# A change to a kernel

A Trainium2 kernel in raw Bass. Each change is traced through the code before it is run; then its result is given, and at the end why.

## The inputs

From the reference program:

~~~python
D_MODEL = 1024
BATCH = 1
SEQ = 256
DEPTH = 2
CHUNK = 64
Q_BLOCK = 128
HEAD_DIM = 64
N_HEADS_TOTAL = D_MODEL // HEAD_DIM
N_HEADS_B = N_HEADS_TOTAL // 4
N_HEADS_A = (N_HEADS_TOTAL - N_HEADS_B) // 2
N_HEADS_C = N_HEADS_TOTAL - N_HEADS_A - N_HEADS_B
DIFF_QK_DIM = HEAD_DIM // 2
DIFF_V_DIM = HEAD_DIM
WIDTH_A = N_HEADS_A * HEAD_DIM
WIDTH_B = N_HEADS_B * DIFF_V_DIM
WIDTH_C = N_HEADS_C * HEAD_DIM
B_QK_WIDTH = N_HEADS_B * 2 * DIFF_QK_DIM
D_MIX = WIDTH_A + WIDTH_B + WIDTH_C
IN_COLS = 3 * WIDTH_A + 2 * B_QK_WIDTH + WIDTH_B + 3 * WIDTH_C
LEFT_CHUNKS = 8
BAND = (LEFT_CHUNKS + 1) * CHUNK
REL_CLIP = 128
D_FF = 2816
NORM_EPS = 1e-6
NEG_INF = -1e30
FFN_RESIDUAL_WEIGHT = 0.5
MEM_LEN = 256
NSA_HEADS = 8
NSA_GROUPS = 2
NSA_HEAD_DIM = 64
CMP_BLOCK = 32
CMP_STRIDE = 16
CMP_HIDDEN = 4 * NSA_HEAD_DIM
SEL_BLOCK = 64
N_SEL = 16
WINDOW = 512
NSA_QBLOCK = 64
FORCE_SCORE = 1e4
GLA_HEADS = 4
GLA_HEAD_DK = 64
GLA_HEAD_DV = 128
GLA_RANK = 16
GLA_TAU = 16.0
def setup_inputs(seed=0):
    out = dict(first_inputs(seed))
    for name, value in second_inputs(seed + 1).items():
        if name != "x":
            out[name + "_2"] = value
    return out
def setup_inputs(seed=0):
    import zlib
    import numpy as np
    out = dict(_drawn_inputs(seed))
    spreads = {}
    factors = {'diff_lambda_q1': 3.687,
     'diff_lambda_k1': 8.0,
     'mem_2': 2.956,
     'ln_mix_2': 8.0,
     'b_merge_2': 8.0,
     'nsa_q_norm_2': 8.0,
     'nsa_k_norm_2': 8.0,
     'cmp_pe_2': 30.772,
     'gla_b_gate_2': 8.0,
     'gla_norm_2': 8.0,
     'mem_norm_2': 8.0,
     'mem_w_kv_2': 2.824,
     'mem_q_norm_2': 8.0,
     'mem_k_norm_2': 8.0,
     'ln_mlp_2': 5.934}
    for name, (base, spread) in spreads.items():
        noise = np.random.default_rng([zlib.crc32(name.encode()), seed]).standard_normal(out[name].shape)
        drawn = base * np.exp(spread * noise) if base else spread * noise
        out[name] = jnp.asarray(drawn.astype(out[name].dtype))
    for name, factor in factors.items():
        out[name] = (out[name] * factor).astype(out[name].dtype)
    return out
~~~

## The kernel

This version passes the check below. Parts that the changes do not touch are left out, as marked.

~~~python
import math
from collections import Counter
from contextlib import ExitStack
from dataclasses import dataclass
from typing import Any
import numpy as np
import concourse.bass as bass
from concourse import mybir
F32 = mybir.dt.float32
F32R = mybir.dt.float32r
BF16 = mybir.dt.bfloat16
I32 = mybir.dt.int32
# ... lines 13 to 15 left out
P = 128
S = 256
MT = S // P
D = 1024
KD = D // P
L = 2
# ... lines 22 to 28 left out
D_FF = 2816
FFN_STRIPS = D_FF // 256
# ... lines 31 to 33 left out
OUT_ORDER = (3, 4, 5, 6, 7, 0, 1, 2)
FFN_PIECES = FFN_STRIPS * 6
# ... lines 36 to 39 left out
PIECES = L * (PIECES1 + PIECES2)
# ... lines 41 to 62 left out
def mix1_order():
    pieces = [("strip", i, j) for i in range(COLS1 // 512) for j in range(4)]
    pieces += [("rows", i, kt) for i, kt in enumerate(OUT_ORDER[:-4])]
    pieces += [("half", m, i) for m in range(MT) for i in range(4)]
    order = []
    for piece in pieces:
        if piece == ("half", 1, 3):
            order.append(("turn",))
        order.append(piece)
        if piece == ("strip", 0, 3):
            order.append(("take", 0))
        for step in MIX1_STEPS.get(piece, "").split():
            what, at = step.split(":")
            if what in ("take", "norm"):
                order.append((what, int(at)))
            elif what == "qk":
                order.append((what, KINDS[at]))
            else:
                order.append((what, KINDS[at[0]], int(at[1])))
    return order
# ... lines 83 to 116 left out
def mix2_order():
    order, merges, work = [], 0, mix2_work()
    for i, name in enumerate(STRIPS2):
        behind = work[(name, merges) if name == "merge" else name]
        merges += name == "merge"
        for j in range(4):
            order.append(("strip", i, j))
            if j == 3:
                order.append(("take", i))
            order += behind[j]
    for b in BRANCHES:
        for i, steps in enumerate(work["rows", b]):
            order.append(("rows", b, i))
            if b == 2 and i < 3:
                order.append(("gate", BRANCHES[i]))
            if i == 3:
                order += [("branch", b, m) for m in range(MT)]
            order += steps
    order.append(("last_branch",))
    return order
def mix2_pieces():
    steps = [step for step in mix2_order() if step[0] in ("strip", "rows")]
    return {step: i for i, step in enumerate(steps)}
@dataclass
class Memory:
    nc: Any
    T: dict
    raw: Any
    hi: Any
    lo: Any
    x: Any
    h_hi: Any
    h_lo: Any
    y_hi: Any
    y_lo: Any
    big: Any
    memkv: Any
    soft: Any
    qT: Any
    kT: Any
    consts: Any
    special: Any
    extra: Any
    small: Any
    psum: Any
def f32(a):
# ... lines 163 to 168 stand in the diff
    "hi", "lo", "used", "rows", "quarter",
    "x_in0", "x_in1", "ident", "const", "rot", "pre1", "pre2", "par", "mem_in", "masks", "angles", "stored", "w1_0", "w1_1",
    "xt", "xhi", "xlo",
    "ss", "var", "guess", "rstd",
    "silu", "prod", "turned", "yhi", "ylo",
    "f", "fss", "fguess", "x",
    "z0", "z1", "z2", "z3", "z4", "z5",
    "qkt", "qk", "score", "mn", "exp", "prob", "pturn", "pt", "o", "rowtile",
    "lsub", "logw",
    "lamp", "lame", "ob_read", "ob_sq", "ob", "obt", "y1hi", "y1lo",
    "z_nk", "z_mk", "z_mv", "z_nq", "z_mq", "z_gr", "z_z3", "z_gqk", "z_gv", "z_cmp", "z_merge",
    "gains", "mkey", "nsq", "rotated",
    "doubled", "wt", "wsum", "hidden",
    "cpe", "cdve", "cact", "gclip", "gexp",
    "cmin", "cshift", "cexp", "cprob", "cturn", "cpt",
    "glt", "glow", "gate", "gabs", "gsig", "gsum", "diff", "decay", "eb", "gread", "go", "og",
    "gscaled", "gt",
    "y2hi", "y2lo", "sigmoid", "branch", "merged",
    "cells", "zeros",
    "act", "dve",
)
def memory(nc, T, stack):
    def sb(name, shape, dtype=F32):
        return stack.enter_context(nc.sbuf_tensor(name, list(shape), dtype))
    with nc.sbuf_tensor("raw", [P, RING, PIECE], F32) as raw:
        pass
    lo = sb("lo", [P, RING, PIECE], F32R)
    return Memory(
        nc=nc, T=T, raw=raw, lo=lo,
        hi=sb("hi", [P, RING_HI, PIECE], F32R),
        x=sb("x", [P, MT, D]),
        h_hi=sb("h_hi", [P, KD, S], F32R),
        h_lo=sb("h_lo", [P, KD, S], F32R),
        y_hi=sb("y_hi", [P, 12, S], F32R),
        y_lo=sb("y_lo", [P, 12, S], F32R),
# ... lines 204 to 212 left out
        psum=stack.enter_context(nc.psum_tensor("psum", [P, 8, 512], F32)),
    )
class Views:
    def __init__(self, M):
# ... lines 217 to 242 left out
        self.pre1 = special[:, 3328:3376].rearrange("p (l i k) -> p l i k", l=L, i=3)
        self.pre2 = special[:, 5600:5648].rearrange("p (l i k) -> p l i k", l=L, i=3)
# ... lines 245 to 341 left out
def sp_program(M, V, sem, landed):
    sp, T = M.nc.sync, M.T
    n = Counter()
    def piece():
# ... lines 346 to 350 left out
        used = slice(0, 2 * half_width(c))
# ... lines 352 to 366 left out
    def second_mixer(layer):
        if layer == 0:
            sp.wait_ge(sem["xlo"], 8 * 3 * L)
            load(V.masks_flat, T["masks"], "masks")
        else:
            sp.wait_ge(sem["x"], 4 * (3 * L + 2 * layer - 1))
# ... lines 373 to 387 left out
        sp.wait_ge(sem["cells"], 1)
        for m in range(MT):
            load(V.pos_i[:, m:m + 1], T["positions"].rearrange("b (p o) -> p (b o)", o=1)[m * P:m * P + P, :], "rot")
        ends = T["positions"].rearrange("b (n t) -> (b n) t", t=16)
        for g in range(2):
            sp.dma_start(V.pos_i[16 * g:16 * g + 15, 2:3], ends[1:16, 15:16],
                         allow_slow_non_contiguous=True).then_inc(sem["rot"], 16)
        load(V.inv_freq, T["consts"][:, 976:984], "rot")
    for layer in range(L):
        if layer == 0:
            first_stage()
        else:
            for _ in range(8):
                piece()
        first_mixer(layer)
        while n["piece"] < layer * PIECES1 + PIECES1 - FFN_PIECES + 8:
            piece()
        if layer == L - 1:
            second_mixer(0)
        while n["piece"] < (layer + 1) * PIECES1:
            piece()
    for layer in range(L):
        while n["piece"] < L * PIECES1 + layer * PIECES2 + 8:
            piece()
        for kv in range(2):
            if kv:
                sp.wait_ge(sem["z_nk"], layer + 1)
            for i, target in enumerate(V.w1[kv]):
                piece()
                sp.dma_start(target, T["w1"][layer, kv, i]).then_inc(sem[f"w1_{kv}"], 16)
        while n["piece"] < L * PIECES1 + (layer + 1) * PIECES2 - 8 * MLP_STRIPS + 8:
            piece()
        if layer + 1 < L:
# ... lines 421 to 429 stand in the diff
    return WIDTH_Z3 if z3 <= at < z3 + 4 else PIECE // 2
def in_mixer(c):
    block, at = divmod(c, PIECES1) if c < L * PIECES1 else divmod(c - L * PIECES1, PIECES2)
    if c < L * PIECES1:
        return FFN_PIECES + 6 <= at < PIECES1 - FFN_PIECES - 4
    return 8 <= at < PIECES2 - 8 * MLP_STRIPS - 4
def pool_program(M, sem):
    pool = M.nc.gpsimd
    quarters = 0
    for c in range(PIECES):
        slot, slot_hi = c % RING, c % RING_HI
        pool.wait_ge(sem["hi"], c + 1)
        parts = 4 if in_mixer(c) else 1
        if parts == 4:
            pool.wait_ge(sem["lo"], c)
        for i in range(parts):
            whole = 2 * half_width(c)
            w = slice(i * whole // parts, (i + 1) * whole // parts)
            t = pool.tensor_tensor(M.lo[:, slot, w], M.raw[:, slot, w], f32(M.hi[:, slot_hi, w]), ALU.subtract)
            if i == parts - 1:
                t.then_inc(sem["lo"], 1)
            elif c < L * PIECES1:
                t.then_inc(sem["quarter"], 1)
                quarters += 1
                pool.wait_ge(sem["quarter"], quarters)
def pe_program(M, V, sem):
    pe, psum, hi, lo = M.nc.tensor, M.psum, M.hi, M.lo
    h_hi, h_lo, y_hi, y_lo, soft, qT, kT = M.h_hi, M.h_lo, M.y_hi, M.y_lo, M.soft, M.qT, M.kT
    n = Counter()
    free = {0: None, 1: None, "turned": None, "out": None}
    def nxt(name, k=1):
        n[name] += k
        return n[name]
# ... lines 463 to 469 left out
    def strip_piece(c, j, a_hi, a_lo, bank, feats=None):
# ... lines 471 to 475 left out
        for i in range(2):
            k = 2 * j + i
            for m in range(MT):
                w = slice(i * cols, i * cols + cols)
                t = product(psum[:, bank + m, 0:cols], a_hi[:, k, m * P:m * P + P], a_lo[:, k, m * P:m * P + P],
                            hi[:, slot_hi, w], lo[:, slot, w], k == 0, k == KD - 1)
        t.then_inc(sem["used"], 1)
    def rows_tile(c, m, kt, a_hi, a_lo, banks, start, stop):
        slot, slot_hi = c % RING, c % RING_HI
        for i in range(2):
            w = slice(i * 512, i * 512 + 512)
            t = product(psum[:, banks[m] + i, :], a_hi[:, kt, m * P:m * P + P], a_lo[:, kt, m * P:m * P + P],
                        hi[:, slot_hi, w], lo[:, slot, w], start, stop)
        return t
    def rows(c, kt, a_hi, a_lo, banks, start, stop=False, second=lambda: None):
        pe.wait_ge(sem["lo"], c + 1)
        for m in range(MT):
            if m:
                second()
            t = rows_tile(c, m, kt, a_hi, a_lo, banks, start, stop)
            if stop and m == 0:
                t.then_inc(sem["rows"], 1)
        t.then_inc(sem["used"], 1)
    def half_rows(c, m, kt, a_hi, a_lo, banks, stop):
        if m == 0:
            pe.wait_ge(sem["lo"], c + 1)
        t = rows_tile(c, m, kt, a_hi, a_lo, banks, False, stop)
        if m:
            t.then_inc(sem["used"], 1)
        elif stop:
            t.then_inc(sem["f"], 1)
    def last_rows(c, kts, a_hi, a_lo, banks, turn, ylo={}):
        for m in range(MT):
# ... lines 509 to 516 stand in the diff
        for pair in pairs:
            if ready == "x_in":
                pe.wait_ge(sem[f"x_in{m}"], 16)
            elif ready and pair % 2 == 0:
                pe.wait_ge(sem[ready], until + 2 * m + pair // 2 + 1)
            if m:
                pe.wait_ge(sem["xlo"], 8 * f + pair + 1)
            for i in range(2):
                k = 2 * pair + i
                t = pe.transpose(psum[:, banks[pair], i * P:i * P + P], src[:, m, k * P:k * P + P], V.ident)
            t.then_inc(sem["xt"], 1)
    def enter(src, banks, ready, until, c, tile_piece, pair_of):
        f = n["feats"]
        for m in range(MT):
            for j in range(4):
                pe.wait_ge(sem["lo"], c + j + 1)
                pe.wait_ge(sem["xlo"], 8 * f + 4 * m + pair_of(j) + 1)
                t = tile_piece(c + j, m, j)
                if m:
                    t.then_inc(sem["used"], 1)
                elif j > 1:
                    turned_tile(src, 1, range(2 * j - 4, 2 * j - 2), banks, ready, until)
        n["feats"] += 1
    def strip_tile(c, m, j):
        slot, slot_hi = c % RING, c % RING_HI
        for i in range(2):
            k, w = 2 * j + i, slice(i * 512, i * 512 + 512)
            t = product(psum[:, m, :], h_hi[:, k, m * P:m * P + P], h_lo[:, k, m * P:m * P + P],
                        hi[:, slot_hi, w], lo[:, slot, w], k == 0, k == KD - 1)
        return t
    def turn_x(banks):
        stage = n["stage"]
        turned_tile(M.x, 0, range(4), banks, "x" if stage else "x_in", 4 * (stage - 1))
    def enter_stage(c, banks):
        stage = n["stage"]
        n["stage"] += 1
        enter(M.x, banks, "x" if stage else "x_in", 4 * (stage - 1), c, strip_tile, lambda j: j)
    def first_stage(banks):
        n["stage"] += 1
        pe.wait_ge(sem["zeros"], 1)
        for _ in range(8):
            pe.matmul(psum[:, OUT, 0:P], M.big[:, 0:P], M.big[:, 0:P], start=True, stop=True)
        pe.wait_ge(sem["ident"], 16)
        for m in range(MT):
            turned_tile(M.x, m, range(4), banks, "x_in", 0)
        for j in range(4):
            pe.wait_ge(sem["lo"], j + 1)
            for m in range(MT):
                pe.wait_ge(sem["xlo"], 4 * m + j + 1)
                t = strip_tile(j, m, j)
            t.then_inc(sem["used"], 1)
        n["feats"] += 1
    def feed_forward(c, strips, gated, n0, turn_next):
        kts = 2 if gated else 4
        def project(c, s):
            second = s == n0 + 1
            if not second:
                pe.wait_ge(sem["prod"], s - (s == n0 + 2))
# ... lines 575 to 581 stand in the diff
        project(c, n0 + 1)
        c += 4
        for s in range(n0 + 2, n0 + strips):
            project(c, s)
            down(c + 4, s - 2)
            c += 4 + kts
        if not gated:
# ... lines 589 to 596 stand in the diff
            slot = i % 2
            wait_free(slot)
            for k in range(count):
                for m in range(MT):
                    t = pe.transpose(psum[:, SCORE[slot], k * S + m * P:k * S + m * P + P],
                                     src[:, m, col + k * P:col + k * P + P], V.ident)
            t.then_inc(sem["qkt"], 1)
            free[slot] = ("qk", nxt("qk"))
    def turn_blocks(slot, cols):
        pe.wait_ge(sem["prob"], nxt("prob"))
        wait_free("turned")
        for i, col in enumerate(cols):
            t = pe.transpose(psum[:, TURNED, i * P:i * P + P], soft[:, slot, 0, col:col + P], V.ident)
        t.then_inc(sem["pturn"], 1)
        free["turned"] = ("pt", nxt("taken"))
    def causal_outs(first, v, col, start, at=(0, 1, 2)):
        for i in range(2):
            pe.wait_ge(sem["pt"], nxt("pt"))
        for block, toks in ((0, slice(0, P)), (1, slice(P, S)), (2, slice(P, S))):
            for g in range(2):
                t = pe.matmul(psum[64 * g:64 * g + 64, OUT, col + toks.start:col + toks.stop], v[g][:, block // 2, :],
                              soft[:, (first + g) % 2, 1, at[block] * P:at[block] * P + P], start=start and block < 2,
                              stop=block != 1, skip_group_check=True)
                if block == 2:
                    t.then_inc(sem["o"], 1)
    def pair_of_scores(first, blocks):
        wait_free(first)
        wait_free(1 - first)
        for i, (cols, weights, moving) in enumerate(blocks):
            for g in range(2):
                half = slice(64 * g, 64 * g + 64)
                t = pe.matmul(psum[:, SCORE[(first + g) % 2], cols], weights[half], moving[half], start=True, stop=True)
                if i == len(blocks) - 1:
                    t.then_inc(sem["score"], 1)
    def causal_scores(first, q, k, ready):
        pe.wait_ge(sem["qk"], ready)
        pair_of_scores(first, ((slice(0, P), q[:, 0:P], k[:, 0:P]), (slice(P, P + S), q[:, P:S], k)))
        for g in range(2):
            free[(first + g) % 2] = ("mn", nxt("mn", 2))
    def mix1(layer, c0, turn_next):
        turned_qk = {}
        def diff_score(u):
# ... lines 639 to 643 left out
            for j in range(2):
                r = slice(32 * (2 * (h % 2) + j), 32 * (2 * (h % 2) + j) + 32)
# ... lines 646 to 659 left out
        def stick_scores(u):
# ... lines 661 to 668 left out
            for block, (keys, toks) in enumerate((((0, P), (0, P)), ((P, S), (P, S)), ((0, P), (P, S)))):
                for g in range(2):
                    half = slice(64 * g, 64 * g + 64)
                    t = pe.matmul(psum[:, SCORE[g], block * P:block * P + P], k[half, slice(*keys)],
                                  q[half, slice(*toks)], start=block == 2, stop=True, skip_group_check=True)
# ... lines 674 to 677 left out
        def stick_turn(u):
            a = soft[:, u % 2, 0, 0:384]
            pe.wait_ge(sem["lsub"], u + 1 + 6 * layer)
            wait_free("turned")
# ... lines 682 to 684 left out
            free["turned"] = ("logw", nxt("logw"))
# ... lines 686 to 692 left out
        for step in mix1_order():
# ... lines 694 to 740 left out
            elif what == "rows":
                i, kt = step[1:]
                if i == 0:
                    pe.wait_ge(sem["z4"], layer + 1)
                pe.wait_ge(sem["y1lo"], 7 * layer + Y1_EVENT[kt])
                rows(c0 + 24 + i, kt, y_hi, y_lo, (0, 2), i == 0, second=lambda: pe.wait_ge(sem["z5"], layer + 1))
            elif what == "half":
                m, i = step[1:]
                kt = OUT_ORDER[-4:][i]
                pe.wait_ge(sem["y1lo"], 7 * layer + Y1_EVENT[kt])
                half_rows(c0 + 24 + KD - 4 + i, m, kt, y_hi, y_lo, (0, 2), i == 3)
            elif what == "turn":
                turn_next()
        return c0 + 24 + KD
    def mix2(layer, c0, turn_next):
# ... lines 756 to 789 left out
        def gla_score(hp, u):
            m, part = u // 2, u % 2
            toks = slice(m * P, m * P + P)
# ... lines 793 to 795 left out
            order = [(hh, i) for i in range(4) for hh in range(2)]
            if u == 2:
                order = order[:4] + [(0, None)] + order[4:] + [(1, None)]
            for hh, i in order:
                half = slice(64 * hh, 64 * hh + 64)
                if i is None:
                    if not hh:
                        wait_free("turned")
# ... lines 804 to 811 left out
                if l < 8:
                    lhsT, rhs = V.decays[l // 4][half, l % 4, toks], V.q_buf[half, l, toks]
                else:
                    lhsT, rhs = V.gla_k[hp][half, toks], V.gla_q[hp][half, toks]
# ... lines 816 to 819 left out
            if u == 2:
                free["turned"] = ("gread", 4 * n["gread"])
        def gla_out(hp, m):
# ... lines 823 to 825 left out
            wait_free("turned")
# ... lines 827 to 834 left out
            free["turned"] = ("og", nxt("og"))
        def gla_step(i):
            if i == 0:
# ... lines 838 to 841 left out
                wait_free("turned")
# ... lines 843 to 845 left out
                free["turned"] = ("glow", layer + 1)
# ... lines 847 to 867 left out
        def nsa_step(i):
            h4 = V.hid[0].rearrange("p (k e n) -> p k e n", k=2, e=2)
            if i == 0:
                pe.wait_ge(sem["z_cmp"], layer + 1)
                wait_free("turned")
# ... lines 873 to 876 left out
                free["turned"] = ("cdve", 8 * layer + 1)
            elif i == 2:
                pe.wait_ge(sem["cdve"], 8 * layer + 3)
                wait_free("turned")
# ... lines 881 to 884 left out
                free["turned"] = ("cdve", 8 * layer + 4)
            elif i == 4:
                pe.wait_ge(sem["cdve"], 8 * layer + 6)
                wait_free("turned")
# ... lines 889 to 894 left out
                free["turned"] = free[0] = ("cdve", 8 * layer + 7)
# ... lines 896 to 915 left out
        def nsa_turn(u):
            if u == 0:
                pe.wait_ge(sem["cprob"], layer + 1)
                wait_free("turned")
# ... lines 920 to 922 left out
                free["turned"] = ("cpt", layer + 1)
# ... lines 924 to 936 left out
        for step in mix2_order():
            what = step[0]
            if what == "strip":
# ... lines 940 to 943 left out
                a_hi, a_lo = (y_hi, y_lo) if name in ("mk", "mv") else (h_hi, h_lo)
                if name == "mk" and j == 0:
                    pe.wait_ge(sem["par"], 16 * (8 * L + 9 * (layer + 1)))
# ... lines 947 to 1017 left out
            elif what == "rows":
# ... lines 1019 to 1026 left out
                if b == 1 and i == 0:
                    for bank in (0, 1, "turned", "out"):
                        wait_free(bank)
                kt = Y2_TILE[b] + i
                pe.wait_ge(sem["y2lo"], 10 * layer + Y2_EVENT[kt])
                rows(piece[step], kt, y_hi, y_lo, ROWS2[b], i == 0, i == 3, second)
            elif what == "last_branch":
                kt = Y2_TILE[1] + 2
                pe.wait_ge(sem["y2lo"], 10 * layer + Y2_EVENT[kt + 1])
                last_rows(last_c, (kt, kt + 1), y_hi, y_lo, ROWS2[1], None)
# ... lines 1037 to 1042 left out
                last_rows(c + 4, range(4, KD), h_hi, h_lo, (4, 6), turn_next)
# ... lines 1044 to 1049 left out
    for layer in range(L):
        if layer:
            enter_stage(c, low)
        c = feed_forward(c, FFN_STRIPS, True, 2 * layer * FFN_STRIPS, turn_low)
# ... lines 1054 to 1057 left out
        c = feed_forward(c, FFN_STRIPS, True, (2 * layer + 1) * FFN_STRIPS, turn_low)
    for layer in range(L):
# ... lines 1060 to 1062 left out
        c = feed_forward(c, MLP_STRIPS, False, 4 * FFN_STRIPS + layer * MLP_STRIPS, turn_low if layer < L - 1 else None)
    assert c == PIECES
def act_program(M, V, sem, landed):
    act, psum, T = M.nc.scalar, M.psum, M.T
    y_hi, soft = M.y_hi, M.soft
# ... lines 1068 to 1079 left out
    def round_piece(c):
# ... lines 1081 to 1087 left out
        used = slice(0, 2 * half_width(c))
        act.activation(M.hi[:, slot_hi, used], M.raw[:, slot, used], ACT.Copy).then_inc(sem["hi"], 1)
# ... lines 1090 to 1095 left out
    def feature_tile(gain, out_hi, banks, m):
        toks = slice(m * P, m * P + P)
        for pair, bank in enumerate(banks):
            act.wait_ge(sem["xt"], 8 * n["feats"] + 4 * m + pair + 1)
            for i in range(2):
                k = 2 * pair + i
                t = act.activation(out_hi[:, k, toks], psum[:, bank, i * P:i * P + P], ACT.Copy,
# ... lines 1103 to 1122 left out
    def row_squares(bank, m, done):
        act.wait_ge(sem[done[0]], done[1])
# ... lines 1125 to 1132 left out
    def last_rows(c, n_kt, bank, norm):
        round_piece(c + AHEAD)
        f = nxt("f")
        if norm:
            row_squares(bank, 0, ("f", f))
            row_guess(0)
        for i in range(AHEAD + 1, n_kt + 3):
            round_piece(c + i)
        def between():
            if norm:
                row_squares(bank, 1, ("used", c + n_kt))
            round_piece(c + n_kt + 3)
            if norm:
                row_guess(1)
            round_piece(c + n_kt + 4)
        return between
    def feed_forward(c, strips, gated, n0, rstd, once=None):
        kts = 2 if gated else 4
        width = kts * P
        act_s = V.work_act[:, :, 0:width]
        def project(c, s):
            bank = 2 if s == n0 + 1 else 0
            for j in range(4):
                round_piece(c + j + AHEAD)
                if gated and j == 3 and s > n0:
                    turn(c, s - 1)
                if not gated and j == (1 if s == n0 + 2 else 3) and s > n0 + 1:
                    turn(c, n0 if s == n0 + 2 else s - 1)
            act.wait_ge(sem["used"], c + 4)
            if s == n0:
                act.wait_ge(sem["rstd"], rstd)
            if s:
                act.wait_ge(sem["prod"], s)
            for m in range(MT):
                t = act.activation(act_s[:, m, :], psum[:, bank + m, 0:width], ACT.Silu if gated else ACT.Relu,
                                   scale=V.scale[:, m:m + 1])
            t.then_inc(sem["silu"], 1)
# ... lines 1170 to 1178 stand in the diff
        project(c, n0 + 1)
        c += 4
        for s in range(n0 + 2, n0 + strips):
            project(c, s)
            for i in range(kts):
                round_piece(c + 4 + i + AHEAD)
                if not gated and s == n0 + 2 and i == 2:
                    turn(c, n0 + 1)
            c += 4 + kts
            if once:
                once(s - n0)
        if gated:
            turn(c, n0 + strips - 1)
            exp_and_ln()
        else:
            for i in range(kts):
                round_piece(c + i + AHEAD)
                if i == 1:
                    turn(c, n0 + strips - 1)
            c += kts
        return c + 4, last_rows(c, 4, 4, gated)
    def turn_qk(kind, first=0, end=4):
        for i, (_, _, count, target, scale) in list(enumerate(V.qk_jobs(kind, M)))[first:end]:
            act.wait_ge(sem["qkt"], nxt("qkt"))
            act.activation(flat(target), psum[:, SCORE[i % 2], 0:count * S], ACT.Copy,
                           scale=scale).then_inc(sem["qk"], 1)
    def exponentials(slot, segments, outs=None):
        prob = soft[:, slot, 0, :]
        mn, total = V.stat[slot][0:2]
        done = nxt("mn", 2) - 2
        for i, (col, width) in enumerate(segments):
            w = slice(col, col + width)
            out = outs[i] if outs else prob[:, w]
            act.wait_ge(sem["mn"], done + 2 if outs else done + 1 + i)
            t = act.activation(out, prob[:, w], ACT.Exp, scale=-1.0, bias=mn[:, i:i + 1], accum_out=total[:, i:i + 1])
        t.then_inc(sem["exp"], 1)
    def high_part(out, src, done, name, scale=1.0):
        act.wait_ge(sem[done[0]], done[1])
        act.activation(out, src, ACT.Copy, scale=scale).then_inc(sem[name], 1)
    def take(dst, bank, y, done):
        for m in range(MT):
            t = act.activation(dst[:, m, :], psum[:, bank + m, 0:dst.shape[2]], ACT.Copy, scale=y[:, m:m + 1])
        t.then_inc(sem[done], 1)
    def mix1(layer, c0, rstd):
# ... lines 1223 to 1231 left out
        for step in mix1_order():
# ... lines 1233 to 1265 left out
            elif what == "O":
                kind, pair = step[1], step[2] // 2
                kt, col = (0 if kind == "band" else 5) + pair, S * (pair % 2)
                high_part(y_hi[:, kt, :], psum[:, OUT, col:col + S], ("o", nxt("o", 2)), "y1hi")
            elif what == "norm" and step[1] == 0:
                rsqrt(V.ob_cells)
            elif what == "norm" and step[1] == 2:
                high_part(flat(y_hi[:, 3:5, :]), psum[:, OUT, :], ("obt", layer + 1), "y1hi")
# ... lines 1274 to 1277 left out
            elif what == "half" and step[1:] == (0, 3):
                rest = last_rows(c0 + 24 + KD - 4, 4, 0, True)
        return c0 + 24 + KD, rest
    def mix2(layer, c0, rstd):
# ... lines 1282 to 1285 left out
        def squares(src, scratch, ss):
            for m in range(MT):
                for h in range(4):
                    t = act.activation(scratch[:, m, P * h:P * h + P], src[:, m, P * h:P * h + P], ACT.Square,
# ... lines 1290 to 1307 left out
        def gla_step(i):
# ... lines 1309 to 1325 left out
            elif i >= 6:
                pair = i - 6
                kts = slice(4 + 2 * pair, 6 + 2 * pair)
                high_part(flat(y_hi[:, kts, :]), psum[:, SCORE[pair], :], ("gt", nxt("gt")), "y2hi", V.gla_gain)
        for step in mix2_order():
# ... lines 1331 to 1333 left out
            elif what == "memory_in":
# ... lines 1335 to 1339 left out
                feature_tile(V.pre2[:, layer, 2, :], y_hi, (4, 5, 6, 7), m)
# ... lines 1341 to 1367 left out
            elif what == "mem_unit":
# ... lines 1369 to 1371 left out
                if 0 <= t - 2 < 4:
                    high_part(y_hi[:, Y2_TILE[2] + t - 2, :], psum[:, OUT, 0:S], ("o", nxt("o")), "y2hi")
# ... lines 1374 to 1397 left out
            elif what == "nsa_unit":
# ... lines 1399 to 1405 left out
                if t % 2 == 0 and t >= 4:
                    o, j = nxt("o", 2), (t - 3) // 4
                    if t % 4 == 2:
                        col = S * (j % 2)
                        high_part(y_hi[:, Y2_TILE[0] + j, :], psum[:, OUT, col:col + S], ("o", o), "y2hi")
# ... lines 1411 to 1421 left out
            elif what == "last_branch":
                rest = last_rows(last_c, 2, 0, False)
# ... lines 1424 to 1427 left out
                rest = last_rows(c + 4, 4, 0, False)
# ... lines 1429 to 1452 left out
    for layer in range(L):
# ... lines 1454 to 1457 left out
        c, rest = feed_forward(c, FFN_STRIPS, True, 2 * layer * FFN_STRIPS, rstd, None if layer else rotations)
# ... lines 1459 to 1461 left out
        c, rest = feed_forward(c, FFN_STRIPS, True, (2 * layer + 1) * FFN_STRIPS, rstd)
    act.wait_ge(sem["pre2"], 16)
    for layer in range(L):
# ... lines 1465 to 1467 left out
        c, rest = feed_forward(c, MLP_STRIPS, False, 4 * FFN_STRIPS + layer * MLP_STRIPS, rstd)
    assert c == PIECES
    rows_out = T["out"].rearrange("b (m p) d -> p (b m) d", p=P)
    for m in range(MT):
        act.wait_ge(sem["x"], 4 * (L * 5 - 1) + 2 * m + 2)
        act.dma_start(rows_out[:, m, :], M.x[:, m, :]).then_inc(sem["stored"], 16)
    act.wait_ge(sem["stored"], 32)
def dve_program(M, V, sem):
    dve, psum, x = M.nc.vector, M.psum, M.x
    y_hi, y_lo, soft = M.y_hi, M.y_lo, M.soft
# ... lines 1478 to 1504 left out
    def feature_tile(gain, out_hi, out_lo, banks, m):
        toks = slice(m * P, m * P + P)
        for pair, bank in enumerate(banks):
            dve.wait_ge(sem["xhi"], nxt("xhi"))
            if gain is None:
                both = slice(2 * pair, 2 * pair + 2)
                t = dve.tensor_tensor(out_lo[:, both, toks], psum[:, bank, 0:S].rearrange("p (i t) -> p i t", i=2),
                                      f32(out_hi[:, both, toks]), ALU.subtract)
            else:
                for i in range(2):
                    k = 2 * pair + i
                    t = dve.scalar_tensor_tensor(out_lo[:, k, toks], psum[:, bank, i * P:i * P + P], gain[:, k:k + 1],
                                                 f32(out_hi[:, k, toks]), ALU.mult, ALU.subtract)
# ... lines 1518 to 1533 left out
    def row_add(bank, m):
        v, t, y = (a[:, m:m + 1] for a in V.f_cells[1:4])
        dve.wait_ge(sem["fguess"], nxt("fguess"))
        own(dve.tensor_scalar(t, y, v, y, ALU.mult, ALU.mult))
        own(dve.tensor_scalar(y, t, 3.0, y, ALU.subtract, ALU.mult))
        for half in range(2):
            w = slice(512 * half, 512 * half + 512)
            dve.scalar_tensor_tensor(x[:, m, w], psum[:, bank + 2 * m + half, :], y, x[:, m, w], ALU.mult,
                                     ALU.add).then_inc(sem["x"], 1)
    def add_norm(gain, bank):
        row_gain(gain, bank, 0)
        row_add(bank, 0)
        def second_tile():
            row_gain(gain, bank, 1)
            row_add(bank, 1)
        return second_tile
    def add_plain(bank, m, done):
        dve.wait_ge(sem[done[0]], done[1])
        for half in range(2):
            w = slice(512 * half, 512 * half + 512)
            dve.tensor_tensor(x[:, m, w], x[:, m, w], psum[:, bank + 2 * m + half, :], ALU.add).then_inc(sem["x"], 1)
    def feed_forward(c, strips, gated, n0, rstd, gain, once=None):
        kts = 2 if gated else 4
        width = kts * P
        act_s, prod_s = V.work_act[:, :, 0:width], V.work_prod[:, :, 0:width]
        col = width if gated else 0
        def product(s):
            bank = 2 if s == n0 + 1 else 0
            dve.wait_ge(sem["silu"], s + 1)
            if s == n0:
                dve.wait_ge(sem["rstd"], rstd)
            for m in range(MT):
                t = dve.scalar_tensor_tensor(prod_s[:, m, :], psum[:, bank + m, col:col + width], V.scale[:, m:m + 1],
                                             act_s[:, m, :], ALU.mult, ALU.mult)
            t.then_inc(sem["prod"], 1)
# ... lines 1569 to 1574 stand in the diff
                for b in range(4):
                    for a in range(4):
                        t = dve.transpose(dst[32 * b:32 * b + 32, :, :, 32 * a:32 * a + 32],
                                          src[32 * a:32 * a + 32, :, :, 32 * b:32 * b + 32])
# ... lines 1579 to 1587 stand in the diff
        turn(n0)
        for s in range(n0 + 1, n0 + strips):
            low(s - 1)
            if once:
                once(s - n0)
            product(s)
            turn(s)
        low(n0 + strips - 1)
        c += 4 * strips + kts * strips
        f = nxt("f")
        if gated:
            return c, add_norm(gain, 4)
        add_plain(4, 0, ("f", f))
        return c, lambda: add_plain(4, 1, ("used", c))
    def low_part(out, src, high, name_hi, name_lo):
        dve.wait_ge(sem[name_hi], nxt(name_hi))
        dve.tensor_tensor(out, src, f32(high), ALU.subtract).then_inc(sem[name_lo], 1)
    def minima(slot, tables, segments, scores=None):
        prob, mn = soft[:, slot, 0, :], V.stat[slot][0]
        dve.wait_ge(sem["score"], nxt("score"))
        wait_used(prob_used, slot)
        for i, ((col, width), table) in enumerate(zip(segments, tables)):
            w = slice(col, col + width)
            dve.tensor_tensor_reduce(prob[:, w], scores[i] if scores else psum[:, SCORE[slot], w], table, 1.0, HUGE,
                                     ALU.add, ALU.min, mn[:, i:i + 1]).then_inc(sem["mn"], 1)
    def normalise(slot, segments, gates):
        prob = soft[:, slot, 0, :]
        total, inverse = V.stat[slot][1:3]
        dve.wait_ge(sem["exp"], nxt("exp"))
        own(dve.reciprocal(inverse[:, 0:len(segments)], total[:, 0:len(segments)]))
        for i, (col, width) in enumerate(segments):
            w = slice(col, col + width)
            t = dve.tensor_scalar(prob[:, w], prob[:, w], inverse[:, i:i + 1], gates[i] if gates else 0.0, ALU.mult,
# ... lines 1621 to 1627 left out
    def take(dst, bank, y, done):
        for m in range(MT):
            t = dve.tensor_scalar(dst[:, m, :], psum[:, bank + m, 0:dst.shape[2]], y[:, m:m + 1], None, ALU.mult)
        t.then_inc(sem[done], 1)
    def mix1(layer, c0, rstd):
# ... lines 1633 to 1646 left out
        def finish(kind, u):
# ... lines 1648 to 1663 left out
            else:
# ... lines 1665 to 1667 left out
                own(dve.scalar_tensor_tensor(V.lb[slot], zt, 0.0, a, ALU.min, ALU.subtract))
                dve.tensor_tensor(a, V.lb[slot], zt, ALU.subtract).then_inc(sem["lsub"], 1)
# ... lines 1670 to 1680 left out
        def outs(kind, u):
            for slot in range(2):
                pt_used[slot] = ("o", nxt("o"))
            kt, col = (0 if kind == "band" else 5) + u // 2, S * (u // 2 % 2)
            low_part(y_lo[:, kt, :], psum[:, OUT, col:col + S], y_hi[:, kt, :], "y1hi", "y1lo")
        def diff_norm(i):
# ... lines 1687 to 1699 left out
            else:
                low_part(flat(y_lo[:, 3:5, :]), psum[:, OUT, :], flat(y_hi[:, 3:5, :]), "y1hi", "y1lo")
        for step in mix1_order():
            what = step[0]
            if what == "take" and step[1] % 2 == 0:
# ... lines 1705 to 1708 left out
                if i == 0:
                    dve.wait_ge(sem["lame"], layer + 1)
                    own(dve.tensor_tensor(V.lams[:, 4:5], V.lams[:, 3:4], V.lams[:, 2:3], ALU.subtract))
                    own(dve.tensor_tensor(V.lams[:, 5:6], V.lams[:, 4:5], V.lam_c[:, 0:1], ALU.subtract))
# ... lines 1713 to 1726 left out
    def rotate(q4, cos, sin, tmps):
# ... lines 1728 to 1732 left out
        dve.tensor_tensor(x1, tmps[0], tmps[1], ALU.subtract)
        return dve.tensor_tensor(x2, tmps[2], tmps[3], ALU.add)
    def mix2(layer, c0, rstd):
# ... lines 1736 to 1740 left out
        done = {}
        def windows(i):
# ... lines 1743 to 1747 left out
            for g in range(2):
                ps4 = psum[:, SCORE[kv], g * S:g * S + S].rearrange("p (n j r) -> p r j n", j=8, r=2)
                for par in range(2):
                    for half in range(2):
                        pr = slice(64 * par, 64 * par + 64)
# ... lines 1753 to 1773 left out
        def mem_step(i):
# ... lines 1775 to 1786 left out
            elif i == 7:
                done["mq"] = rsqrt(V.cells8)
        def mem_unit(t):
            if t < 4:
# ... lines 1791 to 1794 left out
                dve.wait_ge(sem["rstd"], done["mq"])
                for m in range(MT):
                    w = slice(m * S, m * S + S)
# ... lines 1798 to 1801 left out
            if 0 <= t - 2 < 4:
                u = t - 2
                pt_used[u % 2] = ("o", nxt("o"))
                kt = Y2_TILE[2] + u
                low_part(y_lo[:, kt, :], psum[:, OUT, 0:S], y_hi[:, kt, :], "y2hi", "y2lo")
            if t < 4:
                normalise(t % 2, ((0, S), (S, S)), None)
        def gla_step(i):
# ... lines 1810 to 1821 left out
            elif i == 2:
                dve.wait_ge(sem["gsig"], layer + 1)
                own(dve.scalar_tensor_tensor(zt, zt, 0.0, ab, ALU.min, ALU.subtract))
# ... lines 1825 to 1838 left out
            elif i >= 6:
                pair = i - 6
                kts = slice(4 + 2 * pair, 6 + 2 * pair)
                dve.wait_ge(sem["y2hi"], nxt("y2hi"))
                dve.scalar_tensor_tensor(flat(y_lo[:, kts, :]), psum[:, SCORE[pair], :], V.gla_gain,
                                         f32(flat(y_hi[:, kts, :])), ALU.mult, ALU.subtract).then_inc(sem["y2lo"], 1)
        def decay(hp, i):
            csum = V.gla_sum
            if i < 2:
                if i == 0:
                    dve.wait_ge(sem["o" if hp == 0 else "go"], n["o" if hp == 0 else "go"])
                for k in range(4):
# ... lines 1851 to 1853 left out
                    t = dve.tensor_tensor(V.decays[i][:, k, :].rearrange("p (n t) -> p n t", t=2 * half), b3, ref,
                                          ALU.subtract)
# ... lines 1856 to 1935 left out
        def cmp_probs():
# ... lines 1937 to 1947 left out
            dve.tensor_tensor(all3, all3, wide(mn16), ALU.subtract).then_inc(sem["cshift"], 1)
# ... lines 1949 to 1964 left out
        def nsa_unit(t):
# ... lines 1966 to 1969 left out
            if t % 2 == 0 and t >= 4:
                for slot in (1, 0):
                    pt_used[slot] = ("o", nxt("o"))
                if t % 4 == 2:
                    j = (t - 3) // 4
                    col = S * (j % 2)
                    kt = Y2_TILE[0] + j
                    low_part(y_lo[:, kt, :], psum[:, OUT, col:col + S], y_hi[:, kt, :], "y2hi", "y2lo")
# ... lines 1978 to 1990 left out
        def branch(b, m):
# ... lines 1992 to 2002 left out
            for half in range(2):
                w = slice(512 * half, 512 * half + 512)
                dve.tensor_tensor(V.merged[:, m, w], V.merged[:, m, w], g[:, w], ALU.add).then_inc(sem["merged"], 1)
        for step in mix2_order():
            what = step[0]
            if what == "memory_in":
# ... lines 2009 to 2011 left out
                else:
                    feature_tile(V.pre2[:, layer, 2, :], y_hi, y_lo, (4, 5, 6, 7), step[1])
            elif what == "take":
                i = step[1]
                name = names[i]
                if name in ("nk", "mv", "z3", "gv"):
                    dve.wait_ge(sem["used"], piece["strip", i, 3] + 1)
                    dve.wait_ge(sem["rstd"], m_rstd if name == "mv" else rstd)
                    if name == "nk":
                        d6 = V.doubled.rearrange("p (m k g r d) -> p m k g r d", m=MT, k=2, g=2, r=2)
                        for m in range(MT):
                            src = psum[:, 2 * (i % 2) + m, 256:512].rearrange("p (k g d) -> p k g d", k=2, g=2)
                            for k in range(2):
                                t = dve.tensor_scalar(d6[:, m, k], src[:, k].unsqueeze(2).broadcast_to((P, 2, 2, 64)),
                                                      V.scale[:, m:m + 1], None, ALU.mult)
                        t.then_inc(sem["doubled"], 1)
                    cols = slice(0, 256 if name == "nk" else V.dests[name].shape[2])
                    take(V.dests[name][:, :, cols], 2 * (i % 2), V.m_cells[2] if name == "mv" else V.scale, "z_" + name)
                elif name == "merge":
                    cols = slice(512 * merges, 512 * merges + 512)
# ... lines 2032 to 2119 left out
    def query_gain(layer, s):
        if s == 6:
            dve.wait_ge(sem["par"], 16 * (8 * L + 9 * (layer + 1)))
# ... lines 2123 to 2133 left out
    for layer in range(L):
        rstd = x_features(V.pre1[:, layer, 0, :], (2, 3, 4, 5), rest)
        c, rest = feed_forward(c, FFN_STRIPS, True, 2 * layer * FFN_STRIPS, rstd, V.post[0],
# ... lines 2137 to 2140 left out
        c, rest = feed_forward(c, FFN_STRIPS, True, (2 * layer + 1) * FFN_STRIPS, rstd, V.post[2],
                               (lambda s: query_gain(0, s - 2)) if layer == L - 1 else None)
    dve.wait_ge(sem["pre2"], 16)
    for layer in range(L):
# ... lines 2145 to 2147 left out
        c, rest = feed_forward(c, MLP_STRIPS, False, 4 * FFN_STRIPS + layer * MLP_STRIPS, rstd, None,
                               (lambda s: query_gain(1, s)) if layer + 1 < L else None)
    rest()
    assert c == PIECES
def build(nc, T):
    with ExitStack() as stack:
        M = memory(nc, T, stack)
        V = Views(M)
        sem = {name: stack.enter_context(nc.semaphore("s_" + name)) for name in SEMAPHORES}
# ... lines 2157 to 2170 left out
def ffn_pieces(up, down, strips, rows_per):
    u = up.reshape(strips, 4, P, PIECE)
    d = down.reshape(strips, rows_per, P, PIECE)
    out = [u[0], u[1]]
    for i in range(2, strips):
        out += [u[i], d[i - 2]]
    return np.concatenate(out + [d[-2], d[-1]])
def swiglu_pieces(gate, up, down):
    both = np.concatenate([gate.reshape(D, FFN_STRIPS, 256), up.reshape(D, FFN_STRIPS, 256)], 2).reshape(D, -1)
    return ffn_pieces(pieces_of(both, 512), pieces_of(down, 1024), FFN_STRIPS, 2)
def stream_of(a):
    parts = []
    for l in range(L):
# ... lines 2184 to 2192 left out
    for l in range(L):
# ... lines 2194 to 2199 left out
        strips = {"nk": np.concatenate([ks, kw, kc, vc], 1), "nq": q, "z3": low, "mk": mk, "mq": mq, "mv": mv, "gqk": gqk,
# ... lines 2201 to 2204 left out
        for i, name in enumerate(STRIPS2):
            m = i - STRIPS2.index("merge")
            laid["strip", i] = (narrow_pieces(low) if name == "z3" else
                                pieces_of(mg[:, 512 * m:512 * m + 512] if name == "merge" else strips[name], 512))
# ... lines 2209 to 2215 left out
def shape_constants():
# ... lines 2217 to 2242 left out
    lam = [0.8 - 0.6 * math.exp(-0.3 * l) for l in range(L)]
# ... lines 2244 to 2247 left out
def kernel(**inputs):
# ... lines 2249 to 2255 left out
    arrays = {
# ... lines 2257 to 2264 left out
        "w1": np.stack([np.stack([pieces_of(w, 256) for w in a["cmp_w1_2"][l]]) for l in range(L)]),
        "w2": np.ascontiguousarray(a["cmp_w2_2"].reshape(L, 2, 2, P, 64).transpose(0, 3, 1, 2, 4)),
        "w_gate": a["gla_w_gate_2"],
        "pe": np.ascontiguousarray(a["cmp_pe_2"].reshape(L, 2, 16, P).transpose(0, 3, 1, 2)),
        "b_gate": by_tile(a["gla_b_gate_2"]),
        "b_merge": a["b_merge_2"].reshape(L, -1),
# ... lines 2271 to 2284 left out
~~~

## The check

Each version is built for the chip and then run in the instruction-level simulator with its race detector on. The run must end, and the outputs must be finite and agree with the reference within bounds. A version can fail by a data race, a semaphore race, a deadlock, NaN or inf, wrong values, a read of memory that it has not written, or a refusal by the build. The simulator fills memory that was never written with NaN and refuses most reads of bytes that still belong to an earlier tile.

## Change 1, to the kernel above

~~~diff
--- before.py
+++ after.py
@@ -163,6 +163,8 @@
     return a.bitcast(F32)
 def flat(a):
     return a.rearrange("p a b -> p (a b)")
+def by_k(a):
+    return a.rearrange("p (k t) -> p k t", k=2)
 def tiles(a):
     return a.rearrange("p (m c) -> p m c", m=MT)
 SEMAPHORES = (
@@ -421,9 +423,9 @@
             second_mixer(layer + 1)
         while n["piece"] < L * PIECES1 + (layer + 1) * PIECES2:
             piece()
-def halves_before(s):
+def parts_before(s):
     gated = L * 2 * FFN_STRIPS
-    return s if s < gated else gated + 2 * (s - gated)
+    return s + s // FFN_STRIPS if s < gated else gated + 2 * L + 2 * (s - gated)
 def half_width(c):
     at = (c - L * PIECES1) % PIECES2 if c >= L * PIECES1 else 0
     z3 = 4 * STRIPS2.index("z3")
@@ -509,8 +511,8 @@
             for i, kt in enumerate(kts):
                 if m and i == len(kts) - 1 and turn:
                     turn()
-                if m == 0 and i in ylo:
-                    pe.wait_ge(sem["ylo"], ylo[i])
+                if (m, i) in ylo:
+                    pe.wait_ge(sem["ylo"], ylo[m, i])
                 half_rows(c + i, m, kt, a_hi, a_lo, banks, i == len(kts) - 1)
     def turned_tile(src, m, pairs, banks, ready, until):
         f = n["feats"]
@@ -575,7 +577,7 @@
             for j in range(4):
                 strip_piece(c + j, j, h_hi, h_lo, 2 if second else 0)
         def down(c, s):
-            pe.wait_ge(sem["ylo"], halves_before(s + 1))
+            pe.wait_ge(sem["ylo"], parts_before(s + 1))
             for i in range(kts):
                 rows(c + i, (s - n0) % 2 * kts + i, y_hi, y_lo, (4, 6), s == n0 and i == 0)
         c += 4
@@ -589,8 +591,9 @@
             down(c, n0 + strips - 2)
             c += kts
         order = [(strips - s) % 2 * kts + i for s in ((2, 1) if gated else (1,)) for i in range(kts)]
-        done = halves_before(n0 + strips)
-        last_rows(c, order, y_hi, y_lo, (4, 6), turn_next, {0: done - 1, 2: done})
+        done = parts_before(n0 + strips)
+        ylo = {(0, 0): done - 2, (0, 2): done - 1, (1, 2): done} if gated else {(0, 0): done - 1, (0, 2): done}
+        last_rows(c, order, y_hi, y_lo, (4, 6), turn_next, ylo)
         return c + 4
     def turn_qk(kind, first=0, end=4):
         for i, (src, col, count, _, _) in list(enumerate(V.qk_jobs(kind, M)))[first:end]:
@@ -1170,9 +1173,16 @@
         def turn(c, s):
             bank = 4 if s == n0 else 2
             act.wait_ge(sem["used"], c)
+            if gated and s == n0 + strips - 1:
+                for m in range(MT):
+                    kt, toks = (s - n0) % 2 * kts, slice(m * P, m * P + P)
+                    act.wait_ge(sem["turned"], parts_before(s) + m + 1)
+                    act.activation(y_hi[:, kt:kt + 2, toks], by_k(psum[:, bank + m, 0:S]),
+                                   ACT.Copy).then_inc(sem["yhi"], 1)
+                return
             for g in range(kts // 2):
                 kt = (s - n0) % 2 * kts + 2 * g
-                act.wait_ge(sem["turned"], halves_before(s) + g + 1)
+                act.wait_ge(sem["turned"], parts_before(s) + g + 1)
                 act.activation(flat(y_hi[:, kt:kt + 2, :]), psum[:, bank + g, :], ACT.Copy).then_inc(sem["yhi"], 1)
         project(c, n0)
         c += 4
@@ -1569,6 +1579,16 @@
         def turn(s):
             bank = 4 if s == n0 else 2
             dve.wait_ge(sem["prod"], s + 1)
+            if gated and s == n0 + strips - 1:
+                for m in range(MT):
+                    src = prod_s[:, m, :].rearrange("p (k c) -> p k c", k=2)
+                    dst = by_k(psum[:, bank + m, 0:S])
+                    for b in range(4):
+                        for a in range(4):
+                            t = dve.transpose(dst[32 * b:32 * b + 32, :, 32 * a:32 * a + 32],
+                                              src[32 * a:32 * a + 32, :, 32 * b:32 * b + 32])
+                    t.then_inc(sem["turned"], 1)
+                return
             for g in range(kts // 2):
                 src = prod_s[:, :, S * g:S * g + S].rearrange("p m (k c) -> p k m c", k=2)
                 dst = psum[:, bank + g, :].rearrange("p (k m c) -> p k m c", k=2, m=MT)
@@ -1579,9 +1599,16 @@
                 t.then_inc(sem["turned"], 1)
         def low(s):
             bank = 4 if s == n0 else 2
+            if gated and s == n0 + strips - 1:
+                for m in range(MT):
+                    kt, toks = (s - n0) % 2 * kts, slice(m * P, m * P + P)
+                    dve.wait_ge(sem["yhi"], parts_before(s) + m + 1)
+                    dve.tensor_tensor(y_lo[:, kt:kt + 2, toks], by_k(psum[:, bank + m, 0:S]),
+                                      f32(y_hi[:, kt:kt + 2, toks]), ALU.subtract).then_inc(sem["ylo"], 1)
+                return
             for g in range(kts // 2):
                 kt = (s - n0) % 2 * kts + 2 * g
-                dve.wait_ge(sem["yhi"], halves_before(s) + g + 1)
+                dve.wait_ge(sem["yhi"], parts_before(s) + g + 1)
                 dve.tensor_tensor(flat(y_lo[:, kt:kt + 2, :]), psum[:, bank + g, :],
                                   f32(flat(y_hi[:, kt:kt + 2, :])), ALU.subtract).then_inc(sem["ylo"], 1)
         product(n0)
~~~

### Trace

1. The hunks, in order.
 - Helper `by_k`: splits a `[P, 256]` view into `[P, 2, 128]`.
 - `halves_before` becomes `parts_before`: counts for `turned`, `yhi`, `ylo`.
 - PE `last_rows`: the `ylo` dict is keyed by `(m, i)`.
 - PE `down`: uses the new count.
 - PE tail: a new dict, three entries when gated.
 - ACT `turn`: the last gated strip copies per token tile, banks 2 and 3, into `y_hi`.
 - DVE `turn`: the last gated strip transposes per token tile into banks 2 and 3.
 - DVE `low`: the last gated strip subtracts per token tile into `y_lo`.

2. Counts. `FFN_STRIPS` is 11 and `gated` is 44. Each gated call now makes ten single parts and one pair, 12 increments of each semaphore. For n0 = 0, `parts_before(10)` = 10 and `parts_before(11)` = 12. For n0 = 11, strip 20 gives 20 + 1 = 21, which is 12 + 9. Strip 21 gives 22, and `parts_before(22)` = 24. For n0 = 33, strip 43 gives 46 and the end gives 44 + 4 = 48 through the other branch. MLP strip 44 starts at 48 and each later one adds 2, matching `kts // 2` = 2. The constant `2 * L` is 4, one extra part for each of the four gated calls. Counts agree.

3. Waits in `down`. It needs `parts_before(s + 1)`. In the gated loop the last call is `down(c + 4, s - 2)` with s = n0 + 10, so it concerns strip n0 + 8 and needs 9 parts past the base: never the split strip. For n0 = 11 that is `parts_before(20)` = 21, met by the `low` of strip 19. The non-gated extra `down` of `n0 + strips - 2` uses two per strip. This closes.

4. PE tail. Order for gated: s = 2 gives 9 % 2 * 2 = 2, so kt 2, 3; s = 1 gives kt 0, 1. Order is [2, 3, 0, 1]. With done = 12: (0,0) waits 10, the completion of strip 9 in kt 2, 3. (0,2) waits 11, token tile 0 of strip 10. (1,2) waits 12, token tile 1. Does the m = 0 pass read anything of tile 1? `rows_tile` reads `a_hi[:, kt, m * P:m * P + P]` and the same of `a_lo`, so tokens 0 to 127 only. At m = 1, i = 0 and 1 read kt 2, 3, complete since 10. `y_hi` is covered too, since each `ylo` increment follows a wait on the matching `yhi`. The non-gated dict `{(0, 0): done - 1, (0, 2): done}` equals the old condition `m == 0 and i in ylo`. The other visible calls pass no dict, and a tuple test against `{}` is false.

5. DVE `turn`, strip 10, bank 2. `prod_s[:, m, :]` is `[P, 256]`, split to `[P, 2, 128]`; the destination is `psum[:, 2 + m, 0:256]` as `[P, 2, 128]`. Each instruction has shape `[32, 2, 32]` on both sides. Source partitions 32a are tokens and source columns 32b features; destination partitions 32b are features and columns 32a tokens. The old form had `[32, 2, 2, 32]` and the same block rule on the innermost 32; dropping the m dimension leaves each block unchanged. Result: bank 2 + m holds [feature, k, token]. Element type is fp32, 4 bytes, a legal Vector write to PSUM. The ISA gives three free dimensions before and two now, so no new shape pressure.

6. ACT copy. `y_hi[:, kt:kt + 2, toks]` is `[P, 2, 128]`, kt = 10 % 2 * 2 = 0, matching `by_k(...)`. Value at k, token lands at kt + k, token: the same place as the old flat copy of "(k m c)". `low` uses the same views, and `f32` on a two-row slice of tokens is used the same way in `feature_tile`. The subtraction has one PSUM tensor input and one SBUF input, within the skill's PSUM page limit of one PSUM tensor input. Values are right.

7. Is bank 3 free? Gated users of bank 3: `project` of n0 + 1 writes banks 2 and 3 with `bank + m`; ACT's silu reads them, then DVE `product(n0 + 1)` reads after `silu`. All later gated turns before the last use bank 2 only, later projections use banks 0 and 1, and `down` uses `(4, 6)`, that is 4 to 7. DVE's last turn comes long after its own product of n0 + 1, which waited for ACT. No PE write to bank 3 is outstanding: that product's silu waited `used` of those pieces. Bank 3 is clear.

8. Bank 2 reuse. DVE `low(n0 + 9)` reads bank 2 after waiting `yhi`, so ACT is finished with it. DVE then runs `product`, and the transposes wait on its `prod` increment; the Trainium skill's PSUM page states the Vector queue as strict FIFO, so that increment also covers the read in `low`. The strip 9 to strip 10 reuse is unchanged for this bank.

9. Collisions inside the split. Could DVE and ACT be in one bank together? ACT m = 0 reads bank 2 after the m = 0 `turned` increment, while DVE writes bank 3. ACT m = 1 reads bank 3 only after all 16 transposes of m = 1. DVE `low` m = 0 reads bank 2 after ACT's first `yhi`, while ACT may be reading bank 3. DVE `low` m = 1 reads bank 3 after the second `yhi`. The PSUM page's collision rule is per bank and quadrant, and no two engines share one here. Increments come from one engine each in order, so `parts_before(s) + m + 1` names one event.

10. SBUF overlap, the purpose of the change. While PE reads kt 0, 1 tokens 0 to 127, ACT and DVE may write kt 0, 1 tokens 128 to 255. Bytes per partition for kt 0: read 0 to 511, written 512 to 1023; kt 1: read 1024 to 1535, written 1536 to 2047. Disjoint. Would an interval-style detector object? `feature_tile` already writes `out_lo[:, both, toks]` for m = 1 while `enter` multiplies m = 0 tiles, so this pattern is already present.

11. Earlier reader of kt 0, 1. `down` of n0 + 8 reads them. ACT's `turn` keeps `act.wait_ge(sem["used"], c)` ahead of the new branch; at that call c already includes the last `4 + kts`, so `down` of n0 + 8 is complete. DVE writes `y_lo` after `yhi`, inheriting that order.

12. `turn_next` and bank 3. At m = 1, i = 3, PE transposes x, possibly into banks 2 and 3 (the value of `low` in PE is left out). The m = 1, i = 2 wait for done comes first, and done implies DVE's bank 3 read, which implies ACT's. Without that key this would hang on the `x` wait; with it both orders hold.

13. Cycles. DVE: transposes m0, m1, low m0, low m1, then the row gain. ACT: both copies, then `exp_and_ln`, then the `f` wait. PE: m = 0 rows need only `ylo` 11, m = 1 needs 12; both come from DVE without any `f`. The pieces for the m = 1 pass are held exactly as earlier, and ACT has no wait between the two copies except `turned`. `y_hi` rounding order is unchanged. No cycle.

14. Weighing. Every suspicion closed in counts, layout and banks. The riskiest new access is the bank 3 write and read of tile 1 against PE's later x transposes, closed by `(1, 2): done`; next is PE reading tile 0 while tile 1 is written, closed by the token slice in `rows_tile`. Left-out lines using these semaphores cannot be checked. The forecast is a pass.

Verdict before the run: it passes the check (chance of passing: 90 in 100).

### Result

The version passed the check. It also gave the right result on a Trainium2 chip.

## Why change 1 passed

A near version failed with a data race:

~~~text
PsumBankConflict: PSUM bank conflict (core 0): Activation READ(psum) and the earlier DVE WRITE(psum) both use PSUM bank 2, partitions 0-31, and nothing orders them: the earlier instruction is DVE instruction #267 and engine Activation is only synchronized with DVE instructions through #263.
Prior Instruction I-17812 : DVE StreamTranspose out=[dt.float32@psum_set+1248:[[4096, 32], [256, 2], [1, 32]]] in=[dt.float32@big_set+1240320:[[12904, 32], [128, 2], [1, 32]]] 
[cut]
~~~

From that version to this one:

~~~diff
--- before.py
+++ after.py
@@ -1178,5 +1178,5 @@
                     kt, toks = (s - n0) % 2 * kts, slice(m * P, m * P + P)
                     act.wait_ge(sem["turned"], parts_before(s) + m + 1)
-                    act.activation(y_hi[:, kt:kt + 2, toks], by_k(psum[:, bank, :])[:, :, toks],
+                    act.activation(y_hi[:, kt:kt + 2, toks], by_k(psum[:, bank + m, 0:S]),
                                    ACT.Copy).then_inc(sem["yhi"], 1)
                 return
@@ -1583,5 +1583,5 @@
                 for m in range(MT):
                     src = prod_s[:, m, :].rearrange("p (k c) -> p k c", k=2)
-                    dst = by_k(psum[:, bank, :])[:, :, m * P:m * P + P]
+                    dst = by_k(psum[:, bank + m, 0:S])
                     for b in range(4):
                         for a in range(4):
@@ -1604,5 +1604,5 @@
                     kt, toks = (s - n0) % 2 * kts, slice(m * P, m * P + P)
                     dve.wait_ge(sem["yhi"], parts_before(s) + m + 1)
-                    dve.tensor_tensor(y_lo[:, kt:kt + 2, toks], by_k(psum[:, bank, :])[:, :, toks],
+                    dve.tensor_tensor(y_lo[:, kt:kt + 2, toks], by_k(psum[:, bank + m, 0:S]),
                                       f32(y_hi[:, kt:kt + 2, toks]), ALU.subtract).then_inc(sem["ylo"], 1)
                 return
~~~

The easiest break was the overlap inside the split. ACT copies token tile 0 as soon as its transposes finish, while DVE is already transposing tile 1. Nothing makes DVE wait for ACT there, and nothing needs to: `dst = by_k(psum[:, bank + m, 0:S])` puts tile 0 in bank 2 and tile 1 in bank 3. The copy and `low` read with the same `bank + m`.

The near version kept both tiles in bank 2, at disjoint columns, through `by_k(psum[:, bank, :])[:, :, m * P:m * P + P]`. The message names a DVE write at `psum_set+1248`. Bank 2 starts at element 1024, and 1248 - 1024 = 224 = 128 + 96, which is tile m = 1, a = 3, with b = 0 for partitions 0-31. ACT was ordered only through #263, and #267 is four instructions later. That fits the first four transposes of tile 1 following the end of tile 0.

The deciding rule is in the message and the skill's PSUM page: two engines may not use one bank and quadrant at once, even at disjoint columns.

On the PE side, `(0, 2): done - 1` covers tile 0 and `(1, 2): done` covers tile 1, while `rows_tile` reads only the tokens of its own m.

The trace in hindsight. The forecast was right. Step 9 decided it, by placing each ACT and DVE access in its own bank, with steps 4 and 7 supporting it.

Step 12 is false in "Without that key this would hang on the `x` wait". DVE's last `low` waits only on `yhi`, and ACT's copies wait on `turned`, so neither needs PE there. Without `(1, 2): done`, PE could read tile 1 of `y_hi` and `y_lo` unordered, which is a race (not run).

Step 12 also left the value of PE's `low` open. The passing run settles that doubt for the simulator, and the separate chip run gave the right result. The counts recomputed in steps 2 to 4 and the byte ranges in step 10 are correct.

To carry over. When a PSUM tile is split so that one engine drains the first part while another fills the second, check that the parts lie in different banks (or quadrants) and not merely in disjoint columns, and that each consumer's wait counts the parts it reads.
